# A change to a kernel

A Trainium2 kernel in Tile. Each change is traced through the code before it is run; then its result is given, and at the end why.

## The inputs

From the reference program:

~~~python
D_MODEL = 2048
BATCH = 1
SEQ = 256
DEPTH = 1
MIX_WIDTH = D_MODEL
DIFF_WIDTH = MIX_WIDTH // 2
MLA_WIDTH = MIX_WIDTH - DIFF_WIDTH
DIFF_HEAD_DIM = 64
DIFF_V_DIM = 2 * DIFF_HEAD_DIM
DIFF_HEADS = DIFF_WIDTH // DIFF_V_DIM
DIFF_ROT_DIM = DIFF_HEAD_DIM // 4
ROPE_THETA = 500000.0
LAMBDA_INIT_STD = 0.1
MLA_V_DIM = 128
MLA_HEADS = MLA_WIDTH // MLA_V_DIM
MLA_NOPE_DIM = 128
MLA_ROPE_DIM = 64
MLA_ROPE_THETA = 10000.0
Q_LORA_RANK = D_MODEL // 4
KV_LORA_RANK = D_MODEL // 8
D_FF = 4 * D_MODEL
Q_BLOCK = 128
NORM_EPS = 1e-6
N_MOD = 6
DIFF_Q_COLS = DIFF_HEADS * 2 * DIFF_HEAD_DIM
DIFF_K_COLS = DIFF_HEADS * 2 * DIFF_HEAD_DIM
DIFF_V_COLS = DIFF_HEADS * DIFF_V_DIM
IN_COLS = DIFF_Q_COLS + DIFF_K_COLS + DIFF_V_COLS + Q_LORA_RANK + KV_LORA_RANK + MLA_ROPE_DIM
HEAD_DIM = 64
A_Q_HEADS = 12
A_KV_HEADS = 4
A_GROUP = A_Q_HEADS // A_KV_HEADS
WINDOW = 128
BLOCK = 128
B_HEADS = 12
C_HEADS = 4
C_HEAD_DIM = 128
MEM_TOKENS = 256
N_BRANCHES = 3
EPS = 1e-6
def setup_inputs(seed=0):
    out = dict(first_inputs(seed))
    for name, value in second_inputs(seed + 1).items():
        if name != "x":
            out[name + "_2"] = value
    return out
def setup_inputs(seed=0):
    import zlib
    import numpy as np
    out = dict(_drawn_inputs(seed))
    spreads = {}
    factors = {'g_norm_mix': 8.0,
     'lambda_q1': 46.634,
     'lambda_k1': 64.0,
     'lambda_q2': 8.0,
     'lambda_k2': 8.0,
     'g_diff_sub': 7.286,
     'g_q_a': 8.0,
     'g_kv_a': 8.0,
     'g_norm_ffn': 3.498,
     'g_final': 2.795,
     'norm_gain_2': 7.348,
     'mem_norm_gain_2': 8.0,
     'q_gain_a_2': 8.0,
     'k_gain_a_2': 8.0,
     'sinks_a_2': 64.0,
     'q_gain_b_2': 8.0,
     'k_gain_b_2': 8.0,
     'q_gain_c_2': 8.0,
     'k_gain_c_2': 8.0}
    for name, (base, spread) in spreads.items():
        noise = np.random.default_rng([zlib.crc32(name.encode()), seed]).standard_normal(out[name].shape)
        drawn = base * np.exp(spread * noise) if base else spread * noise
        out[name] = __import__('jax').numpy.asarray(drawn.astype(out[name].dtype))
    for name, factor in factors.items():
        out[name] = (out[name] * factor).astype(out[name].dtype)
    return out
~~~

## The kernel

This version passes the check below. Parts that the changes do not touch are left out, as marked.

~~~python
import math
from contextlib import ExitStack
import numpy as np
import concourse.bass as bass
import concourse.tile as tile
from concourse import mybir
from concourse._compat import with_exitstack
F32 = mybir.dt.float32
F32R = mybir.dt.float32r
I32 = mybir.dt.int32
AF = mybir.ActivationFunctionType
ALU = mybir.AluOpType
AX = mybir.AxisListType
P = 128
T = 256
D = 2048
KT = D // P
EPS = 1e-6
BIG = 1e30
LAMBDA_INIT = 0.8 - 0.6 * float(np.exp(-0.3 * 0))
MLA_H, DIFF_H = 8, 8
A_ORDER = [0, 3, 1, 4, 2, 5, 6, 9, 7, 10, 8, 11]
NG = 4
GK = KT // NG
W_IN_STRIPS = [(512, 2), (320, 2)] + [(512, 2)] * 6
W2_STRIPS = [(512, 2), (512, 2), (268, 2), (512, 2), (512, 2), (512, 2), (384, 2), (384, 2), (512, 2)]
SMALL = {}
_off = 0
for _n, _w in [
    ("c", 16), ("g_mix", 16), ("g_ffn", 16), ("g_final", 16), ("g_norm2", 16), ("g_mem", 16),
    ("b_ada", 96), ("g_q_a", 4), ("g_kv_a", 2), ("g_diff", 1), ("qga", 1), ("kga", 1), ("qgb", 1),
    ("kgb", 1), ("qgc", 1), ("kgc", 1), ("sinks", 12), ("b_forget", 12), ("lam", 256),
]:
    SMALL[_n] = (_off, _w)
    _off += _w
NSMALL = _off
CONST = {}
_off = 0
for _n, _w in [("ident", 128), ("inv", 40), ("tri", 128), ("rel", 384), ("mask", 384)]:
    CONST[_n] = (_off, _w)
    _off += _w
NCONST = _off
def slopes():
    return [float(np.float32(2.0) ** np.float32(-8.0 * h / 12.0)) for h in range(1, 13)]
@with_exitstack
def block_kernel(ctx: ExitStack, tc: tile.TileContext, I: dict, out: bass.AP):
    nc = tc.nc
    PSUM = bass.MemoryType.PSUM
    R = dict(inn=1.2, inn3=0.0, lat=0.8, att=1.3, out=1.1, out2=1.1, mk=1.0, ff1=0.5, ff2=0.5)
    B = dict(raw=5, mraw=4, hi=4, lo=4, u=47, tmp=5, mm=3, sc=2, tp=2, o=1)
    A = dict(memp=1, outp=3, mla=1.0, diff=0.8, a=0.7, b=0.6, fly=8, pl=(0, 2, 3, 5, 6), n1=64, gr=(4, 4, 4, 4), pn=8, pl2=1, ahead=0, mp=8, fm=4, y1=2, y2=1, ml=2, m1=1, wl=6, ya=1, yb=1, yf=1)
    cp = ctx.enter_context(tc.tile_pool(name="cp", bufs=1))
    ring = ctx.enter_context(tc.tile_pool(name="ring", bufs=1))
    up = ctx.enter_context(tc.tile_pool(name="up", bufs=1))
    tp = ctx.enter_context(tc.tile_pool(name="tp", bufs=1))
    pp = ctx.enter_context(tc.tile_pool(name="pp", bufs=1, space=PSUM))
    ctx.enter_context(tc.manual_schedule())
    uid = [0]
    def nm(s):
        uid[0] += 1
        return f"{s}_{uid[0]}"
    def U(shape=(P, 512), dt=F32, s="u"):
        return up.tile(list(shape), dt, tag="u", bufs=B["u"], name=nm(s))
    def small(w, s="s"):
        return tp.tile([P, w], F32, tag="small", bufs=11, name=nm(s), padded_shape=[P, 40])
    def tmp(shape=(P, 256), s="t"):
        return tp.tile(list(shape), F32, tag="tmp", bufs=B["tmp"], name=nm(s))
    def bank(tag):
        return pp.tile([P, 512], F32, tag=tag, bufs=B[tag], name=nm(tag))
    consts = cp.tile([P, CONST["tri"][0]], F32, name="consts")
    late = []
    smalls = cp.tile([P, NSMALL], F32, name="smalls")
    posi = cp.tile([P, 2], I32, name="posi")
    nc.sync.dma_start(smalls, I["smalls"])
    nc.sync.dma_start(posi, I["pos"])
    nc.sync.dma_start(consts, I["consts"][:, 0:CONST["tri"][0]])
    xT = cp.tile([P, KT, T], F32, name="xT")
    for q in range(4):
        nc.sync.dma_start(xT[:, 4 * q:4 * q + 4, :], I["xT"][q].rearrange("p (k t) -> p k t", t=T))
    def C(n):
        o, w = CONST[n]
        if o < CONST["tri"][0]:
            return consts[:, o:o + w]
        o -= CONST["tri"][0]
        return late[0][:, o:o + w]
    def S(n, i=None):
        o, w = SMALL[n]
        return smalls[:, o:o + w] if i is None else smalls[:, o + i:o + i + 1]
    ident = C("ident")
    ones = cp.tile([P, P], F32, name="ones")
    nc.gpsimd.memset(ones, 1.0)
    neghalf = cp.tile([P, 32], F32, name="neghalf")
    nc.gpsimd.memset(neghalf, -0.5)
    def act(out_, in_, func=AF.Copy, **kw):
        return nc.scalar.activation(out_, in_, func, **kw)
    def ts(out_, in_, s1, op0, s2=None, op1=None, eng=None, **kw):
        eng = eng or nc.vector
        if op1 is None:
            return eng.tensor_scalar(out_, in_, s1, None, op0, **kw)
        return eng.tensor_scalar(out_, in_, s1, s2, op0, op1, **kw)
    def tt(out_, a, b, op, eng=None):
        return (eng or nc.vector).tensor_tensor(out_, a, b, op)
    def stt(out_, a, s, b, op0, op1, eng=None):
        return (eng or nc.vector).scalar_tensor_tensor(out_, a, s, b, op0, op1)
    def f(ap):
        return ap.bitcast(F32)
    def split(act_t, v):
        act(act_t[:, 0:T], v)
        tt(act_t[:, T:2 * T], v, f(act_t[:, 0:T]), ALU.subtract)
    def mm(o, a, b, start, stop, **kw):
        return nc.tensor.matmul(o, a, b, start=start, stop=stop, **kw)
    def tr(o, i):
        return nc.tensor.transpose(o, i, ident)
    main = []
    plan = []
    at = dict(dma=0, rdy=0, take=0)
    raws, ready = {}, {}
    slot = [0]
    waiting = []
    heads, flying = [], []
    pace = dict(mod=1.0, head=0.0, until=10**6)
    credit = dict(mod=0.0, head=0.0)
    def prefetch():
        while at["rdy"] < min(len(plan), at["take"] + B["hi"]):
            load()
            src, w, plain = plan[at["rdy"]]
            raw = raws[at["rdy"]]
            if plain:
                ready[at["rdy"]] = raw, None
            else:
                hi = ring.tile([P, 1024], F32R, tag="hi", bufs=B["hi"], name=nm("hi"))
                act(hi[:, :w], raw[:, :w])
                lo = ring.tile([P, 1024], F32R, tag="lo", bufs=B["lo"], name=nm("lo"))
                tt(lo[:, :w], raw[:, :w], f(hi[:, :w]), ALU.subtract)
                ready[at["rdy"]] = hi, lo
                raws.pop(at["rdy"])
            at["rdy"] += 1
        load()
    def load():
        while at["dma"] < len(plan) and len(raws) < B["raw"]:
            src, w, _ = plan[at["dma"]]
            raw = ring.tile([P, 1024], F32, tag="raw", bufs=B["raw"], name=nm("raw"))
            nc.sync.dma_start(raw[:, :w], src)
            raws[at["dma"]] = raw
            at["dma"] += 1
    def take():
        r = ready.pop(at["take"])
        raws.pop(at["take"], None)
        at["take"] += 1
        return r
    def later(n, fn):
        waiting.append((slot[0] + n, fn))
    def end_slot():
        slot[0] += 1
        due = [w for w in waiting if w[0] <= slot[0]]
        for w in due:
            waiting.remove(w)
            w[1]()
        for g in list(flying):
            if next(g, None) is None:
                flying.remove(g)
        if heads and len(flying) < A["fly"]:
            credit["head"] = min(credit["head"] + pace["head"], 2.0)
            while heads and credit["head"] >= 1.0:
                credit["head"] -= 1.0
                g = heads.pop(0)
                if next(g, None) is not None:
                    flying.append(g)
        credit["mod"] += pace["mod"]
        while credit["mod"] >= 1.0:
            credit["mod"] -= 1.0
            if gat["step"] < pace["until"]:
                mod_step()
    def idle(n):
        for _ in range(n):
            end_slot()
    def drain():
        while waiting or heads or flying:
            end_slot()
    def land():
        while heads or flying:
            end_slot()
    def do(fn, *a):
        main.append((None, lambda: fn(*a)))
    def run():
        for chunks, g in main:
            if chunks:
                plan.extend(chunks)
        for chunks, g in main:
            if not chunks:
                g()
                continue
            it = g()
            for _ in chunks:
                prefetch()
                next(it)
                end_slot()
    def at_pace(**kw):
        do(lambda: pace.update(kw))
    def ws(srcs, acts, evac, comb=False, plain=()):
        w = 1024
        def body():
            ps = bank("mm")
            n = len(srcs) * (w // P)
            k = 0
            for c in range(len(srcs)):
                hi, lo = take()
                for j in range(w // P):
                    if c in plain:
                        mm(ps[:, 0:T], hi[:, j * P:(j + 1) * P], acts.plain(k), k == 0, k == n - 1)
                        k += 1
                        continue
                    ws_mm(ps, hi[:, j * P:(j + 1) * P], lo[:, j * P:(j + 1) * P], acts[k], k == 0, k == n - 1, comb)
                    k += 1
                if c == len(srcs) - 1:
                    evac(ps)
                yield 1
        main.append(([(s, w, c in plain) for c, s in enumerate(srcs)], body))
    def ws_mm(ps, wh, wl, a, start, stop, comb):
        if comb:
            mm(ps[:, 0:T], wh, a[:, 0:T], start, False)
            mm(ps[:, 0:T], wh, a[:, T:2 * T], False, False)
            mm(ps[:, 0:T], wl, a[:, 0:T], False, stop)
        else:
            mm(ps[:, 0:2 * T], wh, a, start, stop)
            mm(ps[:, 0:T], wl, a[:, 0:T], False, stop, skip_group_check=True)
    def xs(srcs, kpc, n, acts, evac, plain=()):
        def body():
# ... lines 229 to 231 left out
            for c in range(len(srcs)):
# ... lines 233 to 237 left out
                for j in range(0 if c in plain else kpc):
                    wh, wl = hi[:, j * n:(j + 1) * n], lo[:, j * n:(j + 1) * n]
                    a = acts[k]
                    for t in range(2):
                        ah, al = a[:, t * P:(t + 1) * P], a[:, T + t * P:T + (t + 1) * P]
                        mm(ps[t][:, :n], ah, wh, k == 0, False)
                        mm(ps[t][:, :n], ah, wl, False, False)
                        mm(ps[t][:, :n], al, wh, False, k == last)
                    k += 1
# ... lines 247 to 250 left out
    def halves(ps, out_):
        t = tmp(s="hv")
        act(t, ps[:, T:2 * T])
        tt(out_, ps[:, 0:T], t, ALU.add)
    def rsqrt(out_, ssq, n, w):
        ts(out_, ssq, 1.0 / n, ALU.mult, EPS, ALU.add, eng=nc.gpsimd)
        tt(out_, out_, neghalf[:, :w], ALU.pow, eng=nc.gpsimd)
    def sums(accs):
        ps = bank("tp")
        for t in range(2):
            for i, a in enumerate(accs):
                mm(ps[:, t:t + 1], a[:, t * P:(t + 1) * P], ones[:, 0:1], i == 0, i == len(accs) - 1)
        o = cp.tile([P, 2], F32, name=nm("cols"))
        nc.vector.tensor_copy(o, ps[:, 0:2])
        return o
    def rstd_cols(accs, n=D):
        o = sums(accs)
        rsqrt(o, o, n, 2)
        return o
    def bcast(cols):
        ps = bank("tp")
        for t in range(2):
            mm(ps[:, t * P:(t + 1) * P], cols[:, t:t + 1].to_broadcast([P, P]), ident, True, True)
        o = tp.tile([P, T], F32, tag="rstdb", bufs=2, name=nm("rstdb"))
        act(o, ps[:, :T])
        return o
    silu = cp.tile([P, 16], F32, name="silu")
# ... lines 278 to 281 left out
    silu_row = cp.tile([P, D], F32, tag="late", bufs=1, name="silu_row")
# ... lines 283 to 287 left out
    mod = cp.tile([P, 96], F32, name="mod")
    amod = cp.tile([P, 32], F32, name="amod")
    gsteps = []
    gat = dict(dma=0, step=0)
    graw = {}
    mods, gates = {}, {}
    B0 = SMALL["b_ada"][0]
    GROUPS = [[(sum(sizes[:i]), n) for i, n in enumerate(sizes)] for sizes in (A["gr"], (4, 4, 4, 4))]
    NG = len(GROUPS[0])
    def mod_pair(which, g, gain):
        k0, n = GROUPS[which][g]
        b = 48 * which + k0
        def fin():
            o1 = SMALL[gain][0] + k0
            a = amod[:, 16 * which + k0:16 * which + k0 + n]
            stt(a, mod[:, b + 16:b + 16 + n], 1.0, smalls[:, o1:o1 + n], ALU.add, ALU.mult)
            mods[which, g] = mod[:, b:b + n], a
            if which == 0:
                hacts[g] = mod_acts(0, g, (n - 2, n - 1))
        cols = [b + i for i in range(n)] + [b + 16 + i for i in range(n)]
        gsteps.extend((c, h, fin if (c, h) == (cols[-1], 1) else None) for c in cols for h in range(2))
    def mod_gate(which):
        b = 48 * which + 32
        def fin():
            gates[which] = mod[:, b:b + 16]
        gsteps.extend((b + i, h, fin if (i, h) == (15, 1) else None) for i in range(16) for h in range(2))
    def mod_load():
        while gat["dma"] < min(gat["limit"], gat["step"] + B["mraw"]):
            raw = ring.tile([P, 1024], F32, tag="mraw", bufs=B["mraw"], name=nm("mraw"))
            c, h, _ = gsteps[gat["dma"]]
            nc.sync.dma_start(raw, I["wada"][c, h])
            graw[gat["dma"]] = raw
            gat["dma"] += 1
# ... lines 321 to 325 left out
        raw = graw.pop(i)
# ... lines 327 to 334 left out
    def need(d, key):
        while key not in d:
            mod_step()
        return d[key]
# ... lines 339 to 344 left out
    def qk_norm(o, w, d):
        nh = w // d
        sq = U(s="sq")
        act(sq[:, :w], o[:, :w], AF.Square)
        ss = small(nh)
        o3 = o[:, :w].rearrange("p (h d) -> p h d", d=d)
        def norm():
            nc.vector.tensor_reduce(ss, sq[:, :w].rearrange("p (h d) -> p h d", d=d), AX.X, ALU.add)
            rsqrt(ss, ss, d, nh)
        later(2, norm)
        later(3, lambda: tt(o3, o3, ss.unsqueeze(2).to_broadcast([P, nh, d]), ALU.mult))
    def to_fm(srcs, c0, gain):
        ps = bank("tp")
        for b in range(2):
            for t in range(2):
                tr(ps[:, b * T + t * P:b * T + (t + 1) * P], srcs[t][:, c0 + b * P:c0 + (b + 1) * P])
        o = U(s="fm")
        if gain is None:
            act(o, ps)
        else:
            act(o, ps, AF.Copy, scale=gain)
        return o
    def sq_acc(acc, src, first):
        sq = U(s="sq2")
        act(sq, src, AF.Square)
        if first:
            tt(acc, sq[:, 0:T], sq[:, T:2 * T], ALU.add, eng=nc.gpsimd)
        else:
            tt(acc, acc, sq[:, 0:T], ALU.add, eng=nc.gpsimd)
            tt(acc, acc, sq[:, T:2 * T], ALU.add, eng=nc.gpsimd)
    plains = {}
    def mod_acts(which, g, keep=()):
# ... lines 377 to 382 left out
        for j in range(n):
            o.append(U(dt=F32R, s="hact"))
            act(o[j][:, 0:T], t[j], AF.Identity, bias=sh[:, j:j + 1])
            if j in keep:
                if j == keep[0]:
                    pl = U(s="plain")
                plains[g, j] = pl[:, (j % 2) * T:(j % 2) * T + T]
                act(plains[g, j], t[j], AF.Identity, bias=sh[:, j:j + 1])
        for j in range(n):
            stt(o[j][:, T:], t[j], sh[:, j:j + 1], f(o[j][:, 0:T]), ALU.add, ALU.subtract)
        return o
    posf = cp.tile([P, 2], F32, name="posf")
    cosT = cp.tile([P, 2, 40], F32, name="cosT")
    sinT = cp.tile([P, 2, 40], F32, name="sinT")
    lam = cp.tile([P, 1], F32, name="lam")
    gdiff = cp.tile([P, 1], F32, name="gdiff")
    def tables():
        gp = nc.gpsimd
        gp.tensor_copy(posf, posi)
        TWO_PI = 2.0 * math.pi
# ... lines 403 to 405 left out
        MAGIC = 1.5 * 2**23
        PIF = 3.1415925
# ... lines 408 to 422 left out
    def sines():
        for tab in (sinT, cosT):
            act(tab, tab, AF.Sin)
    def lambdas():
        le = small(2)
        o0, _ = SMALL["lam"]
        for i in range(2):
            lp = tmp((P, 64))
            tt(lp, smalls[:, o0 + 128 * i:o0 + 128 * i + 64], smalls[:, o0 + 128 * i + 64:o0 + 128 * i + 128], ALU.mult)
            nc.vector.tensor_reduce(le[:, i:i + 1], lp, AX.X, ALU.add)
        act(le, le, AF.Exp)
        tt(lam, le[:, 1:2], le[:, 0:1], ALU.subtract)
        ts(lam, lam, -LAMBDA_INIT, ALU.add)
        ts(gdiff, S("g_diff"), 1.0 - LAMBDA_INIT, ALU.mult)
# ... lines 437 to 452 left out
    PLAIN = [(g, s) for g in range(NG) for s in A["pl"] if g < NG - 1 or s < 2]
    class Late:
        def __init__(self, fn, plain=None):
            self.fn = fn
            self.fp = plain
        def __getitem__(self, i):
            return self.fn()[i]
        def plain(self, i):
            return self.fp(i)
    def in_strip(g, s):
# ... lines 463 to 465 left out
        def evac(ps):
            for t in range(2):
                if g == 0:
                    proj[s, t] = U(s="proj")
                    act(proj[s, t][:, :n], ps[t][:, :n])
                elif (2 * s + t) * A["pn"] % 16 < A["pn"]:
                    p = U(s="part")
                    act(p[:, :n], ps[t][:, :n])
                    later(A["pl2"], lambda p=p, t=t: tt(proj[s, t][:, :n], p[:, :n], proj[s, t][:, :n], ALU.add, eng=nc.gpsimd))
                else:
                    tt(proj[s, t][:, :n], ps[t][:, :n], proj[s, t][:, :n], ALU.add)
# ... lines 477 to 481 left out
    def x_norm():
# ... lines 483 to 494 left out
        rx = cp.tile([P, 2], F32, name="rx")
# ... lines 496 to 512 left out
    for g in range(NG):
        do(lambda g=g: need(hacts, g))
        if g == NG - 1:
            at_pace(mod=R["inn3"], until=10**6)
        else:
            k0, n = GROUPS[0][g + 1]
            at_pace(mod=R["inn"] * n / GROUPS[0][g][1], until=4 * (k0 + n) + A["ahead"])
        for s in range(8 if g < NG - 1 else 2):
            in_strip(g, s)
    cqs = cp.tile([P, 4], F32, name="cqs")
# ... lines 523 to 540 left out
    def lat_act(s, k, gcol):
        ps = bank("tp")
        for t in range(2):
            tr(ps[:, t * P:(t + 1) * P], proj[s, t][:, k * P:(k + 1) * P])
        a = U(dt=F32R, s="lact")
        act(a[:, 0:T], ps[:, :T], AF.Copy, scale=gcol)
        stt(a[:, T:], ps[:, :T], gcol, f(a[:, 0:T]), ALU.mult, ALU.subtract)
        return a
    ckv, cq = [], []
    def lat_acts():
        later(4, lambda: cq.extend(lat_act(0, k, S("g_q_a", k)) for k in range(2)))
        later(5, lambda: cq.extend(lat_act(0, k, S("g_q_a", k)) for k in range(2, 4)))
        later(6, lambda: ckv.extend(lat_act(1, k, S("g_kv_a", k)) for k in range(2)))
        later(7, rope_keys)
    def rope_keys():
        ps = bank("tp")
        for t in range(2):
            tr(ps[:, t * P:(t + 1) * P], krd[t])
        krT[0] = U((P, T), s="krT")
        act(krT[0], ps[:, :T])
    qr, qrT, vm = [], [], []
    qnT, knT = {}, {}
    def qr_evac(ps):
        for t in range(2):
            o = U(s="qr")
            act(o, ps[t])
            rope(o.rearrange("p (h d) -> p h d", d=64), 8, 32, t, 0, nc.vector)
            qr.append(o)
# ... lines 569 to 583 left out
    def kn_chunk(h2):
        lat_chunk(I["wkvb_k"][h2], knT, ckv, 4 * h2, 2)
    def qn_chunk(h2):
        lat_chunk(I["wqb_n"][h2], qnT, cq, 2 * h2, 4)
    def v_chunk(s):
        def evac(ps):
            vs = []
            for t in range(2):
                o = U(s="vm")
                act(o, ps[t])
                vs.append(o)
            vm.append(vs)
        xs([I["wkvb_v"][s]], 2, 512, ckv, evac)
    def maxes(sc, scale):
        m = small(2)
        nc.vector.tensor_reduce(m, sc.rearrange("p (q k) -> p q k", k=T), AX.X, ALU.max, negate=True)
        ts(m, m, scale, ALU.mult)
        return m
    def exps(sc, scale, m):
        e = U(s="e")
        sm = small(2)
        for q in range(2):
            act(e[:, q * T:(q + 1) * T], sc[:, q * T:(q + 1) * T], AF.Exp, scale=scale, bias=m[:, q:q + 1],
                accum_out=sm[:, q:q + 1])
        return e, sm
    def pT(e):
        ps = bank("tp")
        for k in range(2):
            for q in range(2):
                tr(ps[:, k * T + q * P:k * T + (q + 1) * P], e[:, q * T + k * P:q * T + (k + 1) * P])
        o = U(s="pT")
        act(o, ps)
        return o
    def full_att(parts, scale, v, vc, done):
# ... lines 618 to 626 left out
        for q in range(2):
            ts(e[:, q * T:(q + 1) * T], e[:, q * T:(q + 1) * T], r[:, q:q + 1], ALU.mult)
        for _ in range(A["yf"]):
            yield 1
        pt = pT(e)
# ... lines 632 to 641 left out
        def done(o):
            a = U(dt=F32R, s="mix")
            t = tmp(s="om")
            act(t, o[:, :T])
            act(a[:, 0:T], t)
            def low():
                tt(a[:, T:], t, f(a[:, 0:T]), ALU.subtract)
                mix[8 + h] = a
            later(1, low)
        yield from full_att([(qnT[h], knT[h]), (qr_, krT[0][r0:r0 + 64, :])], 192 ** -0.5, vm[h // 4], (h % 4) * P, done)
    dqT, dkT = {}, {}
    def diff_rope(s):
        for t in range(2):
            rope(proj[s, t].rearrange("p (h d) -> p h d", d=64), 8, 8, t, 32, nc.gpsimd)
    def diff_fm(s):
        dst, h0 = (dqT, 4 * (s - 2)) if s < 4 else (dkT, 4 * (s - 4))
        for b in range(2):
            o = to_fm([proj[s, 0], proj[s, 1]], 256 * b, None)
            for i in range(2):
                dst[h0 + 2 * b + i] = o[:, i * T:(i + 1) * T]
    def diff_head(h):
# ... lines 663 to 675 left out
        for q in range(2):
            sl = slice(q * T, (q + 1) * T)
            ts(e0[:, sl], e0[:, sl], r0[:, q:q + 1], ALU.mult)
            stt(e0[:, sl], e1[:, sl], r1[:, q:q + 1], e0[:, sl], ALU.mult, ALU.add)
        for _ in range(A["y1"]):
            yield 1
        pt = pT(e0)
# ... lines 683 to 698 left out
        for q in range(2):
            ts(o[:, q * P:(q + 1) * P], o[:, q * P:(q + 1) * P], ss[:, q:q + 1], ALU.mult)
        for _ in range(A["y2"]):
            yield 1
        ps = bank("tp")
# ... lines 704 to 709 left out
        p = mixp[h // 2][:, (h % 2) * T:(h % 2) * T + T]
        act(p, ps[:, :T], AF.Copy, scale=gdiff)
        def low():
            tt(a[:, T:], p, f(a[:, 0:T]), ALU.subtract)
            mix[h] = a
        later(1, low)
    def resid(ps, gate, k):
        stt(xT[:, k, :], ps[:, 0:T], gate[:, k:k + 1], xT[:, k, :], ALU.mult, ALU.add)
        stt(xT[:, k, :], ps[:, T:2 * T], gate[:, k:k + 1], xT[:, k, :], ALU.mult, ALU.add)
    def sumsq(accs, src, k, scale=None):
        kw = {} if scale is None else {"scale": scale}
        if k in (0, KT - 1):
            accs.append(tp.tile([P, T], F32, tag="accs", bufs=3, name=nm("acc")))
            act(accs[-1], src, AF.Square, **kw)
        else:
            t = tmp(s="sqs")
            act(t, src, AF.Square, **kw)
            tt(accs[0], accs[0], t, ALU.add, eng=nc.gpsimd)
    macts, memr = [], []
    memacc = cp.tile([P, T], F32, name="memacc")
    def mem_prep():
        raws_ = {}
        first = not memr
        macts.clear()
        if first and A["memp"]:
            for q in range(9):
                if q < 8:
                    raws_[q] = U(s="mem")
                    nc.sync.dma_start(raws_[q], I["memT"][q])
                if q:
                    raw = raws_[q - 1]
                    sq_acc(memacc, raw, q == 1)
                    for j in range(2):
                        act(raw[:, j * T:(j + 1) * T], raw[:, j * T:(j + 1) * T], AF.Copy,
                            scale=S("g_mem", 2 * q - 2 + j))
                        macts.append(raw[:, j * T:(j + 1) * T])
                yield 1
            return
        n = A["ml"]
        for q in range(9 + n):
            if q < 8:
                raws_[q] = U(s="mem")
                nc.sync.dma_start(raws_[q], I["memT"][q])
            if n <= q < 8 + n:
                for j in range(2):
                    a = U(dt=F32R, s="mact")
                    act(a[:, 0:T], raws_[q - n][:, j * T:(j + 1) * T], AF.Copy, scale=S("g_mem", 2 * (q - n) + j))
                    macts.append(a)
                if first:
                    sq_acc(memacc, raws_[q - n], q == n)
            if q > n:
                raw = raws_.pop(q - n - 1)
                for j in range(2):
                    k = 2 * (q - n - 1) + j
                    stt(macts[k][:, T:], raw[:, j * T:(j + 1) * T], S("g_mem", k), f(macts[k][:, 0:T]), ALU.mult,
                        ALU.subtract)
            yield 1
    mkT, mv = [], []
    def mem_strip(s):
        def evac(ps):
            kn = []
            for t in range(2):
                o = U(s="mkv")
                act(o, ps[t], AF.Copy, scale=memr[0][:, t:t + 1])
                if s == 0:
                    kn.append(o)
                    qk_norm(o, 512, P)
                else:
                    mv.append(o)
            if s == 0:
                later(7, lambda: mkT.extend([to_fm(kn, 0, S("kgc")), to_fm(kn, 256, S("kgc"))]))
        xs([I["wmem"][s, i] for i in range(8)], 2, 512, Late(lambda: macts, lambda k: macts[k]), evac,
           range(8) if s == 0 and A["memp"] else ())
    do(lat_norm)
    at_pace(mod=R["lat"])
    do(lat_acts)
    for s in (2, 4, 6):
        in_strip(NG - 1, s)
    do(lambda: [diff_rope(s) for s in (2, 4)])
    xs([I["wqb_r"][i] for i in range(2)], 2, 512, cq, qr_evac)
    kn_chunk(0)
    qn_chunk(0)
    v_chunk(0)
    do(lambda: qrT.extend([to_fm(qr, 0, None), to_fm(qr, 256, None)]))
    do(lambda: heads.extend([mla_head(h) for h in range(8)]))
    at_pace(head=A["mla"], mod=R["att"])
    qn_chunk(1)
    kn_chunk(1)
    do(diff_fm, 2)
    qn_chunk(2)
    v_chunk(1)
    do(diff_fm, 4)
    qn_chunk(3)
    do(lambda: heads.extend([diff_head(h) for h in range(4)]))
    in_strip(NG - 1, 3)
    do(lambda: later(2, lambda: diff_rope(3)))
    in_strip(NG - 1, 5)
    do(lambda: later(2, lambda: diff_rope(5)))
    do(lambda: later(A["fm"], lambda: diff_fm(3)))
    do(lambda: later(A["fm"] + 1, lambda: diff_fm(5)))
    in_strip(NG - 1, 7)
    do(lambda: later(A["fm"] + 1, lambda: heads.extend([diff_head(h) for h in range(4, 8)])))
    at_pace(head=A["diff"], mod=R["out"])
    half = {}
    def wait_heads(n):
        while sum(m is None for m in mix[8:]) > 0:
            end_slot()
    do(wait_heads, 0)
    def store_half(nb):
        def evac(ps):
            if nb % 2 == 0:
                half[nb // 2] = U(s="half")
            act(half[nb // 2][:, (nb % 2) * T:(nb % 2) * T + T], ps[:, :T])
        return evac
    for nb in range(16):
        if nb == A["mp"]:
            do(lambda: heads.append(mem_prep()))
        ws([I["wout"][nb, 1]], Late(lambda: mix[8:]), store_half(nb), True)
    do(drain)
    do(need, gates, 0)
    at_pace(mod=R["out2"])
    if A["mp"] > 15:
        do(lambda: heads.append(mem_prep()))
    at_pace(head=1.0)
    acc1 = []
    def add_half(nb):
        def evac(ps):
            h = half[nb // 2][:, (nb % 2) * T:(nb % 2) * T + T]
            tt(h, ps[:, :T], h, ALU.add)
            stt(xT[:, nb, :], h, gates[0][:, nb:nb + 1], xT[:, nb, :], ALU.mult, ALU.add)
            later(1 if nb == KT - 1 else 2, lambda: sumsq(acc1, xT[:, nb, :], nb))
        return evac
    for nb in range(16):
        ws([I["wout"][nb, 0]], Late(lambda: mix, lambda k: mixp[k // 2][:, (k % 2) * T:(k % 2) * T + T]), add_half(nb), True,
           (0,) if A["outp"] and nb % A["outp"] == A["outp"] - 1 else ())
    facts = []
    def f_acts(gs):
        for g in gs:
            need(mods, (1, g))
            facts.extend(mod_acts(1, g))
    def ff_norm():
        r = rstd_cols(acc1)
        def fin():
            rb[0] = bcast(r)
            later(1, lambda: f_acts([0, 1]))
        later(1, fin)
    do(lambda: later(2, ff_norm))
    do(lambda: later(4, lambda: memr.append(rstd_cols([memacc]))))
    at_pace(mod=R["mk"])
    mem_strip(0)
    def wait_facts(n):
        while len(facts) < n:
            end_slot()
    do(wait_facts, 8)
    at_pace(mod=R["ff1"])
    hid = {}
    def hid_at(i):
        return hid[i // 2][:, (i % 2) * T:(i % 2) * T + T]
    def ff1_half(i):
        def evac(ps):
            if i % 2 == 0:
                hid[i // 2] = U(s="hid")
            act(hid_at(i), ps[:, 0:T])
        ws([I["wff1"][i, 0]], facts, evac, True)
    def ff1_rest(i, full):
        def evac(ps):
            if full and i % 2 == 0:
                hid[i // 2] = U(s="hid")
            h = hid_at(i)
            if full:
                act(h, ps[:, 0:T], AF.Relu)
                act(h, h, AF.Square)
                return
            tt(h, ps[:, 0:T], h, ALU.add)
            def relu2():
                act(h, h, AF.Relu)
                act(h, h, AF.Square)
            later(2, relu2)
        if full:
            ws([I["wff1"][i, 0], I["wff1"][i, 1]], facts, evac, True)
        else:
            ws([I["wff1"][i, 1]], Late(lambda: facts[8:]), evac, True)
    N1 = A["n1"]
    for i in range(N1):
        if i == N1 - 1:
            do(f_acts, [2, 3])
        ff1_half(i)
    for i in range(64):
        ff1_rest(i, i >= N1)
    do(need, gates, 1)
    def late_consts():
        late.append(cp.tile([P, NCONST - CONST["tri"][0]], F32, tag="late", bufs=1, name="late", padded_shape=[P, D]))
        nc.sync.dma_start(late[0], I["consts"][:, CONST["tri"][0]:])
    do(late_consts)
    aa = {}
    def ff_acts(q, ks):
        for k in ks:
            a = U(dt=F32R, s="ffa")
            split(a, hid_at(16 * q + k))
            aa[q, k] = a
    gg = cp.tile([P, 16], F32, name="gg")
    acc1b, acc2 = [], []
    do(lambda: tt(gg, S("g_final"), S("g_norm2"), ALU.mult))
    at_pace(head=0.5)
    do(ff_acts, 0, range(16))
    for q in range(4):
        for nb in range(16):
            def evac(ps, q=q, nb=nb):
                resid(ps, gates[1], nb)
                if q == 3:
                    def squares():
                        sumsq(acc1b, xT[:, nb, :], nb)
                        sumsq(acc2, xT[:, nb, :], nb, S("g_final", nb))
                    later(2, lambda: mk_hn(nb))
                    later(2, squares)
            if q < 3 and nb == 13:
                do(ff_acts, q + 1, range(6))
            ws([I["wff2"][q, nb, 0], I["wff2"][q, nb, 1]], Late(lambda q=q: [aa[q, k] for k in range(16)]), evac)
        if q < 3:
            do(ff_acts, q + 1, range(6, 16))
    hn, rbs = [], []
    r2 = cp.tile([P, 2], F32, name="r2")
    def mk_hn(k):
        a = U(dt=F32R, s="hn")
        act(a[:, 0:T], xT[:, k, :], AF.Copy, scale=gg[:, k:k + 1])
        hn.append(a)
        later(2, lambda: stt(a[:, T:], xT[:, k, :], gg[:, k:k + 1], f(a[:, 0:T]), ALU.mult, ALU.subtract))
    def norm2():
        r1, s2 = rstd_cols(acc1b), sums(acc2)
        tt(r2, s2, r1, ALU.mult)
        tt(r2, r2, r1, ALU.mult)
        rsqrt(r2, r2, D, 2)
        tt(r2, r2, r1, ALU.mult)
        later(2, lambda: rbs.extend([bcast(r1), bcast(r2)]))
    def x2_block(k):
        stt(xT[:, k, :], xT[:, k, :], S("g_final", k), rbs[0], ALU.mult, ALU.mult)
    do(lambda: later(4, norm2))
    def strip2(s, evac):
        n, kpc = W2_STRIPS[s]
        key, i = {512: ("w2a", [0, 1, 3, 4, 5, 8]), 268: ("w2b", [2]), 384: ("w2c", [6, 7])}[n]
        i = i.index(s)
        xs([I[key][i, c] for c in range(8)], kpc, n, hn, evac)
    def win_norm(s, d, fms):
        def evac(ps):
            qn = [U(s="qn"), U(s="qn")]
            for t in range(2):
                act(qn[t], ps[t], AF.Copy, scale=r2[:, t:t + 1])
            for t in range(2):
                qk_norm(qn[t], 512, d)
            later(A["wl"] if s == 1 else 5, lambda: [dst.append(to_fm(qn, c, g)) for dst, c, g in fms])
        strip2(s, evac)
    qaT, kaT, qcT, qbT, kbT = [], [], [], [], []
    va = []
    fb = cp.tile([P, 2, 12], F32, name="fb")
    lf = cp.tile([P, 2, 12], F32, name="lf")
    cq8 = cp.tile([P, 2, 12], F32, name="cq8")
    ckT = cp.tile([12, T], F32, name="ckT")
    SEG = ((0, P), (P, 3 * P))
    SL = slopes()
    sc64 = 64 ** -0.5
    def va_evac(ps):
        vv = U(s="va")
        for t in range(2):
            va.append(vv[:, t * T:(t + 1) * T])
            act(va[t], ps[t][:, :256], AF.Copy, scale=r2[:, t:t + 1])
            stt(fb[:, t, :], ps[t][:, 256:268], r2[:, t:t + 1], S("b_forget"), ALU.mult, ALU.add)
    win_norm(0, 64, [(qaT, 0, S("qga")), (qaT, 256, S("qga"))])
    if A["m1"]:
        do(lambda: heads.append(mem_prep()))
        at_pace(head=1.0)
    win_norm(1, 64, [(qaT, 0, S("qga")), (kaT, 256, S("kga"))])
    if not A["m1"]:
        do(lambda: heads.append(mem_prep()))
        at_pace(head=1.0)
    strip2(2, va_evac)
    win_norm(8, P, [(qcT, 0, S("qgc")), (qcT, 256, S("qgc"))])
    yo = {}
    pair_o = {}
    def tri_rest(e, v, vc, h, done):
        ps = bank("tp")
        for b in range(3):
            tr(ps[:, b * P:(b + 1) * P], e[:, b * P:(b + 1) * P])
        pt = U(s="pt3")
        act(pt[:, 0:3 * P], ps[:, 0:3 * P])
        yield 1
        i = h % 2
        if i == 0:
            pair_o[0] = bank("o")
        o, r0 = pair_o[0], 64 * i
        mm(o[r0:r0 + 64, 0:T], v[0][:, vc:vc + 64], pt[:, 0:T], True, True)
        mm(o[r0:r0 + 64, P:T], v[1][:, vc:vc + 64], pt[:, T:3 * P], False, True, skip_group_check=True)
        if i:
            done(o)
    def y_tile(b):
        if b // 2 not in yo:
            yo[b // 2] = U(s="yo")
        return yo[b // 2][:, (b % 2) * T:(b % 2) * T + T]
    def a_head(n):
        pr, r0 = n // 2, 64 * (n % 2)
        h = A_ORDER[n]
        qT = qaT[pr // 2][r0:r0 + 64, (pr % 2) * T:(pr % 2) * T + T]
        kb = (h // 3) // 2
        sc = bank("sc")
        mm(sc[:, 0:P], qT[:, 0:P], kaT[0][r0:r0 + 64, kb * T:kb * T + P], True, True)
        mm(sc[:, P:3 * P], qT[:, P:T], kaT[0][r0:r0 + 64, kb * T:kb * T + T], True, True)
        e = U(s="ea")
        stt(e[:, 0:3 * P], C("rel"), -SL[h] / sc64, sc[:, 0:3 * P], ALU.mult, ALU.add)
        m, sm, sk = small(2), small(2), small(2)
        for q, (a0, a1) in enumerate(SEG):
            nc.vector.tensor_reduce(m[:, q:q + 1], e[:, a0:a1], AX.X, ALU.max)
        ts(m, m, sc64, ALU.mult, S("sinks", h), ALU.max)
        ts(sk, m, -1.0, ALU.mult, S("sinks", h), ALU.add)
        ts(m, m, -1.0, ALU.mult)
        yield 1
        for q, (a0, a1) in enumerate(SEG):
            act(e[:, a0:a1], e[:, a0:a1], AF.Exp, scale=sc64, bias=m[:, q:q + 1], accum_out=sm[:, q:q + 1])
        act(sk, sk, AF.Exp)
        yield 1
        tt(sm, sm, sk, ALU.add)
        nc.vector.reciprocal(sm, sm)
        for q, (a0, a1) in enumerate(SEG):
            ts(e[:, a0:a1], e[:, a0:a1], sm[:, q:q + 1], ALU.mult)
        yield 1
        for _ in range(A["ya"]):
            yield 1
        yield from tri_rest(e, va, (h // 3) * 64, n, lambda o: act(y_tile(pr), o[:, :T]))
    def c_head(h):
        sl = slice((h % 2) * T, (h % 2) * T + T)
        yield from full_att([(qcT[h // 2][:, sl], mkT[h // 2][:, sl])], P ** -0.5, mv, h * P,
                            lambda o: act(y_tile(12 + h), o[:, :T]))
    def forget():
        fbf, lff = fb.rearrange("p t h -> p (t h)"), lf.rearrange("p t h -> p (t h)")
        u, w, l = small(24), small(24), small(24)
        stt(u, fbf, -1.0, fbf, ALU.mult, ALU.min)
        act(u, u, AF.Exp)
        ts(w, u, 1.0, ALU.add)
        act(l, w, AF.Ln)
        stt(u, w, -1.0, u, ALU.add, ALU.subtract)
        nc.vector.reciprocal(w, w)
        tt(u, u, w, ALU.mult)
        tt(l, l, u, ALU.subtract)
        stt(lff, fbf, 0.0, l, ALU.min, ALU.subtract)
    def forget2():
        tri = C("tri")
        ps = bank("tp")
        mm(ps[:, 0:12], tri, lf[:, 0, :], True, True)
        mm(ps[:, 16:28], ones, lf[:, 0, :], True, False)
        mm(ps[:, 16:28], tri, lf[:, 1, :], False, True)
        for t in range(2):
            ts(cq8[:, t, :], ps[:, 16 * t:16 * t + 12], 1.0 / sc64, ALU.mult)
        ps = bank("tp")
        mm(ps[:12, 0:P], lf[:, 0, :], tri, True, True)
        mm(ps[:12, P:T], lf[:, 0, :], ones, True, False)
        mm(ps[:12, P:T], lf[:, 1, :], tri, False, True)
        ts(ckT, ps[:12, 0:T], -1.0 / sc64, ALU.mult)
    vb = [[], []]
    def b_head(h):
        pr, r0 = h // 2, 64 * (h % 2)
        qT = qbT[pr // 2][r0:r0 + 64, (pr % 2) * T:(pr % 2) * T + T]
        kT = kbT[pr // 2][r0:r0 + 64, (pr % 2) * T:(pr % 2) * T + T]
        sc = bank("sc")
        sel = consts[0:12, h:h + 1].to_broadcast([12, P])
        mm(sc[:, 0:P], qT[:, 0:P], kT[:, 0:P], True, False)
        mm(sc[:, 0:P], sel, ckT[:, 0:P], False, True)
        mm(sc[:, P:3 * P], qT[:, P:T], kT, True, False)
        mm(sc[:, P:3 * P], sel, ckT, False, True)
        e = U(s="eb")
        m, sm = small(2), small(2)
        for q, (a0, a1) in enumerate(SEG):
            stt(e[:, a0:a1], sc[:, a0:a1], cq8[:, q, h:h + 1], C("mask")[:, a0:a1], ALU.add, ALU.add)
            nc.vector.tensor_reduce(m[:, q:q + 1], e[:, a0:a1], AX.X, ALU.max)
        ts(m, m, -sc64, ALU.mult)
        yield 1
        for q, (a0, a1) in enumerate(SEG):
            act(e[:, a0:a1], e[:, a0:a1], AF.Exp, scale=sc64, bias=m[:, q:q + 1], accum_out=sm[:, q:q + 1])
        yield 1
        nc.vector.reciprocal(sm, sm)
        for q, (a0, a1) in enumerate(SEG):
            ts(e[:, a0:a1], e[:, a0:a1], sm[:, q:q + 1], ALU.mult)
        yield 1
        for _ in range(A["yb"]):
            yield 1
        yield from tri_rest(e, vb[h // 6], (h % 6) * 64, h, lambda o: act(y_tile(6 + pr), o[:, :T]))
    at_pace(head=A["a"])
    do(forget)
    do(lambda: later(6, lambda: heads.extend([a_head(n) for n in range(12)] + [c_head(h) for h in range(4)])))
    mem_strip(1)
    do(lambda: later(3, forget2))
    win_norm(3, 64, [(qbT, 0, S("qgb")), (qbT, 256, S("qgb"))])
    win_norm(4, 64, [(qbT, 0, S("qgb")), (kbT, 256, S("kgb"))])
    win_norm(5, 64, [(kbT, 0, S("kgb")), (kbT, 256, S("kgb"))])
    for s in range(2):
        def evac(ps, s=s):
            for t in range(2):
                o = U(s="vb")
                act(o[:, :384], ps[t][:, :384], AF.Copy, scale=r2[:, t:t + 1])
                vb[s].append(o)
        strip2(6 + s, evac)
    do(lambda: heads.extend([b_head(h) for h in range(12)]))
    at_pace(head=A["b"])
    zt, ya = {}, {}
    def y_acts(b):
        z, y = zt[b], yo[b]
        tt(y, y, z, ALU.mult)
        a = []
        def high():
            for i in range(2):
                a.append(U(dt=F32R, s="ya"))
                act(a[i][:, 0:T], y[:, i * T:(i + 1) * T])
        def low():
            for i in range(2):
                tt(a[i][:, T:], y[:, i * T:(i + 1) * T], f(a[i][:, 0:T]), ALU.subtract)
                ya[2 * b + i] = a[i]
        later(2, lambda: act(z, z, AF.Sigmoid))
        later(3, lambda: tt(y, y, z, ALU.mult))
        later(4, high)
        later(5, low)
    for n, nb in enumerate(list(range(6)) + list(range(12, 16)) + list(range(6, 12))):
        def evac(ps, nb=nb):
            if nb % 2 == 0:
                zt[nb // 2] = U(s="z")
            z = zt[nb // 2][:, (nb % 2) * T:(nb % 2) * T + T]
            halves(ps, z)
            tt(z, z, rbs[1], ALU.mult)
            if nb % 2 and not 6 <= nb < 12:
                later(2, lambda: y_acts(nb // 2))
        ws([I["wz"][nb, 0], I["wz"][nb, 1]], hn, evac)
        if n >= 12:
            do(lambda n=n: [x2_block(k) for k in range(4 * n - 48, 4 * n - 44)])
    do(land)
    do(lambda: [later(1 + i // 2, lambda i=i: y_acts(3 + i)) for i in range(3)])
    yt = []
    BR = ((0, 6), (6, 12), (12, 16))
    gs = {}
    def gate(nb, b):
        def evac(ps):
            g = tp.tile([P, T], F32, tag="g", bufs=3, name=nm("g"))
            halves(ps, g)
            tt(g, g, rbs[1], ALU.mult)
            later(2, lambda: act(g, g, AF.Sigmoid))
            gs[nb, b] = g
        ws([I["wg"][nb, b, 0], I["wg"][nb, b, 1]], hn, evac)
    def branch(nb):
        def body():
            ps = None
            for c in range(2):
                hi, lo = take()
                for k in range(8 * c, 8 * c + 8):
                    b = 0 if k < 6 else 1 if k < 12 else 2
                    k0, k1 = BR[b]
                    if k == k0:
                        ps = bank("mm")
                    j = (k % 8) * P
                    ws_mm(ps, hi[:, j:j + P], lo[:, j:j + P], ya[k], k == k0, k == k1 - 1, False)
                    if k == k1 - 1:
                        u = tmp(s="ub")
                        halves(ps, u)
                        tt(gs[nb, b], gs[nb, b], u, ALU.mult)
                        if b:
                            tt(gs[nb, 0], gs[nb, 0], gs[nb, b], ALU.add)
                if c:
                    a = U(dt=F32R, s="yt")
                    split(a, gs[nb, 0])
                    yt.append(a)
                yield 1
        main.append(([(I["wbr"][nb, c], 1024, False) for c in range(2)], body))
    for nb in range(16):
        for b in range(3):
            gate(nb, b)
        branch(nb)
    for nb in range(16):
        def evac(ps, nb=nb):
            o = tmp(s="out")
            tt(o, ps[:, 0:T], xT[:, nb, :], ALU.add)
            tt(o, ps[:, T:2 * T], o, ALU.add)
            nc.sync.dma_start(out[nb], o)
        ws([I["wout2"][nb, 0], I["wout2"][nb, 1]], yt, evac)
    run()
def _ws(w):
    k, n = w.shape
    kc = min(8, k // P)
    return np.ascontiguousarray(
        w.reshape(k // (kc * P), kc, P, n // P, P).transpose(3, 0, 2, 1, 4).reshape(n // P, k // (kc * P), P, kc * P))
def _xs(w, n, kpc):
    k, nn = w.shape
    return np.ascontiguousarray(
        w.reshape(k // (kpc * P), kpc, P, nn // n, n).transpose(3, 0, 2, 1, 4).reshape(nn // n, k // (kpc * P), P, kpc * n))
def _cols(v):
    return np.asarray(v).reshape(-1, P).T
def _rep(v):
    v = np.asarray(v).reshape(1, -1)
    return np.broadcast_to(v, (P, v.shape[1]))
def _fm(x, n):
    return np.ascontiguousarray(x.T.reshape(KT // n, n, P, T).transpose(0, 2, 1, 3).reshape(KT // n, P, n * T))
def _constants():
    c = np.zeros((P, NCONST), np.float32)
    def put(n, v):
        o, w = CONST[n]
        c[:, o:o + w] = v
    put("ident", np.eye(P))
    i = np.arange(P)
    put("tri", (i[:, None] <= i[None, :]))
    d = (i[:, None] - i[None, :]).astype(np.float32)
    cur = np.where(d >= 0, d, BIG)
    prev = np.where(d + P < P, d + P, BIG)
    put("rel", np.concatenate([cur, prev, cur], 1))
    m = np.where(d >= 0, 0.0, -BIG)
    put("mask", np.concatenate([m, np.zeros_like(m), m], 1))
    f32 = np.float32
    def inv(dim, theta):
        e = np.arange(0, dim, 2, dtype=f32) / f32(dim)
        return (f32(1.0) / np.power(f32(theta), e).astype(f32)).astype(f32)
    put("inv", np.concatenate([inv(64, 10000.0), inv(16, 500000.0)])[None, :])
    return c
def pack(i):
    g = {k: np.asarray(v) for k, v in i.items()}
    A = {}
    sm = np.zeros((P, NSMALL), np.float32)
    def put(n, v):
        o, w = SMALL[n]
        sm[:, o:o + w] = v
    put("c", _cols(g["c"][0]))
    put("g_mix", _cols(g["g_norm_mix"][0]))
    put("g_ffn", _cols(g["g_norm_ffn"][0]))
    put("g_final", _cols(g["g_final"]))
    put("g_norm2", _cols(g["norm_gain_2"][0]))
    put("g_mem", _cols(g["mem_norm_gain_2"][0]))
    put("b_ada", _cols(g["b_ada"][0]))
    put("g_q_a", _cols(g["g_q_a"][0]))
    put("g_kv_a", _cols(g["g_kv_a"][0]))
    put("g_diff", _cols(g["g_diff_sub"][0]))
    for n, s in (("qga", "q_gain_a_2"), ("kga", "k_gain_a_2"), ("qgb", "q_gain_b_2"), ("kgb", "k_gain_b_2")):
        put(n, np.concatenate([g[s][0], g[s][0]])[:, None])
    put("qgc", _cols(g["q_gain_c_2"][0]))
    put("kgc", _cols(g["k_gain_c_2"][0]))
    put("sinks", _rep(g["sinks_a_2"][0]))
    put("b_forget", _rep(g["b_forget_2"][0]))
    put("lam", _rep(np.concatenate([g[n][0] for n in ("lambda_q1", "lambda_k1", "lambda_q2", "lambda_k2")])))
# ... lines 1248 to 1273 left out
    def perm(w, axis):
        s = list(w.shape)
        s[axis:axis + 1] = [12, 64]
        return np.take(w.reshape(s), A_ORDER, axis=axis).reshape(w.shape)
# ... lines 1278 to 1285 left out
def build(shapes):
    import concourse.bacc as bacc
    nc = bacc.Bacc("TRN2", target_bir_lowering=False, num_devices=1)
    I = {}
    for n, (shape, dt) in shapes.items():
        I[n] = nc.dram_tensor(f"in_{n}", shape, dt, kind="ExternalInput").ap()
    out = nc.dram_tensor("out", (16, P, T), F32, kind="ExternalOutput").ap()
    with tile.TileContext(nc) as tc:
        block_kernel(tc, I, out)
    return nc
def kernel(**inputs):
    from concourse.bass_utils import run_bass_kernel_spmd
    A = pack(inputs)
    nc = build({n: (a.shape, mybir.dt.from_np(a.dtype)) for n, a in A.items()})
    r = run_bass_kernel_spmd(nc, [{f"in_{n}": a for n, a in A.items()}], core_ids=[0])
    o = r.results[0]["out"]
    return np.ascontiguousarray(o.reshape(D, T).T).reshape(1, T, D)
~~~

## The check

Each version is built for the chip and then run in the instruction-level simulator with its race detector on. The run must end, and the outputs must be finite and agree with the reference within bounds. A version can fail by a data race, a semaphore race, a deadlock, NaN or inf, wrong values, a read of memory that it has not written, or a refusal by the build. The simulator fills memory that was never written with NaN and refuses most reads of bytes that still belong to an earlier tile. Tile gives a tile its slot at its first write; tiles of one tag take their slots in the order in which the code first writes them, while other ready work may be reordered; a deadlock over slots is found when the kernel is built.

## Change 1, to the kernel above

~~~diff
--- before.py
+++ after.py
@@ -46,9 +46,9 @@
 def block_kernel(ctx: ExitStack, tc: tile.TileContext, I: dict, out: bass.AP):
     nc = tc.nc
     PSUM = bass.MemoryType.PSUM
-    R = dict(inn=1.2, inn3=0.0, lat=0.8, att=1.3, out=1.1, out2=1.1, mk=1.0, ff1=0.5, ff2=0.5)
+    R = dict(inn=1.2, inn3=0.0, lat=0.8, att=1.3, out=1.1, out2=1.0, mk=1.0, ff1=0.5, ff2=0.5)
     B = dict(raw=5, mraw=4, hi=4, lo=4, u=47, tmp=5, mm=3, sc=2, tp=2, o=1)
-    A = dict(memp=1, outp=3, mla=1.0, diff=0.8, a=0.7, b=0.6, fly=8, pl=(0, 2, 3, 5, 6), n1=64, gr=(4, 4, 4, 4), pn=8, pl2=1, ahead=0, mp=8, fm=4, y1=2, y2=1, ml=2, m1=1, wl=6, ya=1, yb=1, yf=1)
+    A = dict(memp=0, outp=3, mla=1.0, diff=0.8, a=0.7, b=0.6, fly=8, pl=(0, 2, 3, 5, 6), n1=64, gr=(4, 4, 4, 4), pn=8, pl2=1, ahead=0, mp=6, fm=4, y1=2, y2=1, ml=2, m1=1, wl=6, ya=1, yb=1, yf=1, mv0=1, f2=3)
     cp = ctx.enter_context(tc.tile_pool(name="cp", bufs=1))
     ring = ctx.enter_context(tc.tile_pool(name="ring", bufs=1))
     up = ctx.enter_context(tc.tile_pool(name="up", bufs=1))
@@ -857,6 +857,8 @@
     do(lambda: later(4, lambda: memr.append(rstd_cols([memacc]))))
     at_pace(mod=R["mk"])
     mem_strip(0)
+    if A["mv0"]:
+        mem_strip(1)
     def wait_facts(n):
         while len(facts) < n:
             end_slot()
@@ -974,11 +976,13 @@
             act(va[t], ps[t][:, :256], AF.Copy, scale=r2[:, t:t + 1])
             stt(fb[:, t, :], ps[t][:, 256:268], r2[:, t:t + 1], S("b_forget"), ALU.mult, ALU.add)
     win_norm(0, 64, [(qaT, 0, S("qga")), (qaT, 256, S("qga"))])
-    if A["m1"]:
+    if A["mv0"]:
+        at_pace(head=1.0)
+    elif A["m1"]:
         do(lambda: heads.append(mem_prep()))
         at_pace(head=1.0)
     win_norm(1, 64, [(qaT, 0, S("qga")), (kaT, 256, S("kga"))])
-    if not A["m1"]:
+    if not A["m1"] and not A["mv0"]:
         do(lambda: heads.append(mem_prep()))
         at_pace(head=1.0)
     strip2(2, va_evac)
@@ -1093,8 +1097,9 @@
     at_pace(head=A["a"])
     do(forget)
     do(lambda: later(6, lambda: heads.extend([a_head(n) for n in range(12)] + [c_head(h) for h in range(4)])))
-    mem_strip(1)
-    do(lambda: later(3, forget2))
+    if not A["mv0"]:
+        mem_strip(1)
+    do(lambda: later(A["f2"], forget2))
     win_norm(3, 64, [(qbT, 0, S("qgb")), (qbT, 256, S("qgb"))])
     win_norm(4, 64, [(qbT, 0, S("qgb")), (kbT, 256, S("kgb"))])
     win_norm(5, 64, [(kbT, 0, S("kgb")), (kbT, 256, S("kgb"))])
~~~

### Trace

1. The hunks, in diff order.
 - `R["out2"]` goes from 1.1 to 1.0: the rate of `mod_step` during the second `wout` pass.
 - `A`: `memp` 1→0, `mp` 8→6, new keys `mv0=1`, `f2=3`. `memp=0` sends the first `mem_prep` down the split path (16 F32R `mact` tiles of tag `u`) and empties the `plain` range of `mem_strip(0)`.
 - `mem_strip(1)` now follows `mem_strip(0)`, before the feed-forward part. It makes two `mkv` tiles (tag `u`) and uses `mm` banks.
 - The second `mem_prep` is no longer queued around `win_norm(1, ...)`.
 - The late `mem_strip(1)` is gone, and `forget2` is delayed by `A["f2"]` = 3, as before.

2. `out2`. `need(gates, 0)` is called before this pace begins, and `f_acts` calls `need(mods, (1, g))`, which steps until the key exists. A slower pace can only move steps later. `mod_step` is partly left out, but the `while key not in d` loop covers the value.

3. Split `mem_prep`, values. `first = not memr` is true, `n = 2`, q runs 0..10. At q=2 raw 0 gives `macts[0..1]` high halves; at q=3 `stt(macts[k][:, T:], ...)` with k=0,1 fills the low halves. At q=9 raw 7 gives `macts[14..15]`; at q=10 their low halves. `sq_acc(memacc, raws_[q - n], q == n)` initializes at q=2. `do(drain)` runs the generator to its end before the second `wout` pass. Is `memacc` complete before `rstd_cols([memacc])`? Yes: that call comes after the drain and Tile orders the read.

4. Split `mem_strip(0)`. With `plain=()` each chunk has hi and lo; kpc=2, n=512, k reaches 15, and `acts[k]` slices `T + t*P` up to 512 of a 512-wide tile. `memr[0]` is read in the evac at the eighth slot and appended by `later(4, ...)`. In bounds and in time.

5. Slots of tag `u` (47) during `mem_prep`. By the drain, the persistent tiles are `mix` 16, `mixp` 4 (h//2 for 8 heads), `half` 8: 28. At q=9 there are 16 `mact`, raws 6 and 7, and one `sq2`: 19. The total is 47. Could a diff head still hold tiles then? `diff_head` is partly left out. By the printed paces its last head is popped one slot before `mem_prep`, and q=9 comes some nine slots after that. It appears to fit with nothing to spare.

6. `mem_strip(1)` placement. `macts` still holds the 16 split tiles, since nothing clears it before another `mem_prep`. The evac appends to `mv` two tiles; `c_head` reads `mv` later through `full_att`. The weights `I["wmem"][1, i]` are appended to the plan in main's order. Data is right. Those two tiles now live through the whole feed-forward part, alongside the two `mkT` tiles: 4 instead of 2.

7. Does the feed-forward part have two spare slots? At `f_acts([2, 3])`, before `ff1_half(63)`: `hid` 32, facts 8, `mkT` 2, `mv` 2 = 44, and 8 more are wanted. The unchanged version wanted 50 there too, so waiting was already needed: the release comes from the matmuls of i=63. Their weights were readied by `prefetch` before chunk 62 (up to take+4), so TensorE can run them while ScalarE waits. This closes, provided the `need` calls find their keys, which about 31 steps at pace 0.5 make likely.

8. `ff_acts(0, range(16))`. The 32 `hid` tiles plus 4 give 36 once the facts have been released by already issued matmuls. Sixteen `ffa` tiles are added while 8 `hid` tiles are released: 44 at the end, with no stop.

9. `if q < 3 and nb == 13: do(ff_acts, q + 1, range(6))`, with q=0. Base: `hid` 24, `aa[0, *]` 16, `mkT` 2, `mv` 2 = 44. k=0: 45. k=1: 46, then `hid[8]` is released: 45. k=2: 46. k=3: 47, then `hid[9]` goes: 46. k=4: 47. k=5: a 48th tile is wanted. Its partner `hid[10]` is read by that same split, so it cannot be released first. Before the change the base was 42 and k=5 made 46.

10. Who can release a slot for k=5? `mkT` and `mv` are read only by `c_head`, far later. `hid[11..31]` are read by later splits. `aa[0, k]` is read by every `nb` up to 15 through `[aa[q, k] for k in range(16)]`. So the first release needs the matmuls of nb=15, chunks 30 and 31 of this q.

11. Can nb=15 run while the first write for k=5 waits? That write is `act(act_t[:, 0:T], v)` on ScalarE. The weights need `act(hi[:, :w], raw[:, :w])` on ScalarE too. The last `prefetch` before the `do` ran ahead of chunk 25 with take=25, so chunks 25..28 are ready. Chunk 29 (second half of nb=14) gets its `hi` in the `prefetch` before chunk 26, which the code writes after `ff_acts`. The Trainium skill's PSUM page says ScalarE and VectorE queues are strict FIFO. In written order, chunk 29's `hi` stands behind the waiting act, the act waits for nb=15, and nb=15 waits for chunk 29. VectorE stops likewise: the k=5 `tt` of `split` precedes the `resid` of nb=13.

12. Could the order be changed to avoid this cycle? The slot wait does not forbid other ready work from being placed first; the tag `hi` is a different tag and its write could be moved ahead. The kernel enters `tc.manual_schedule()`, which suggests written order on each engine, and no printed line says that ScalarE work is hoisted. That is the uncertainty. q=1 has 8 fewer `hid` tiles and does not meet the limit.

13. The removed late strip. `c_head` needs `mkT`, `mv`, `qcT`, and `win_norm(8, ...)` appends `qcT` five slots after its evac, before the twelve `a_head` entries have been popped at 0.7. `forget2` reads `lf`, written by `do(forget)` earlier in the code. `b_head` comes after several strips. No missing producer.

14. Ranking. Values, indices and producers hold. The fault met first is slots of tag `u`: two longer-lived `mv` tiles push the sixth early `ffa` tile to a 48th slot, with its release behind ScalarE work written after it. With written order per engine this is a cycle that the build would find; with hoisting it would survive. The forecast is a deadlock at build.

Verdict before the run: it deadlocks (chance of passing: 36 in 100).

### Result

The version deadlocked.

~~~text
DeadlockException: Deadlock detected!
Tile raw_1805_9787 (needed by I-9788, InstDMACopy from kernel.py::143) is waiting for a slot of tag 'raw' of pool 'ring' (bufs=5); all of that tag's slots are held by raw_1782_9651, raw_1785_9675, raw_1789_9698, raw_1792_9722, raw_1796_9745.
Tile ffa_1802_9780 (needed by I-9781, InstActivation from kernel.py::95) is waiting for a slot of tag 'u' of pool 'up' (bufs=47); all of that tag's slots are held by ffa_1690_9104, ffa_1691_9107, ffa_1692_9110, ffa_1693_9113, ffa_1694_9116, ffa_1695_9119, ffa_1696_9122, ffa_1697_9125, ffa_1698_9128, ffa_1699_9131, ffa_1700_9134, ffa_1701_9137, ffa_1702_9140, ffa_1703_9143, ffa_1704_9146, ffa_1705_9149, ffa_1797_9765, ffa_1798_9768, ffa_1799_9771, ffa_1800_9774, ffa_1801_9777, fm_1070_4605, fm_1072_4612, hid_1188_5375, hid_1198_5443, hid_1208_5511, hid_1218_5579, hid_1228_5647, hid_1238_5715, h [cut]
If the tiles on a line above must be live at the same time, raise bufs= for their tag or give some of them another tag.
  line 1304, in kernel: nc = build({n: (a.shape, mybir.dt.from_np(a.dtype)) for n, a in A.items()})
  line 1298, in build: with tile.TileContext(nc) as tc:
~~~

## Trying a fix

Steps 9 to 11 found it: `ffa_1802_9780` is k=5, behind `ffa_1690` to `ffa_1705` (`aa[0, *]`) and `ffa_1797` to `ffa_1801` (k=0..4). The `u` list is cut. The early batch must stop at five tiles, with the sixth deferred past nb=15.

~~~diff
--- before.py
+++ after.py
@@ -926,8 +926,8 @@
                     later(2, squares)
             if q < 3 and nb == 13:
-                do(ff_acts, q + 1, range(6))
+                do(ff_acts, q + 1, range(5))
             ws([I["wff2"][q, nb, 0], I["wff2"][q, nb, 1]], Late(lambda q=q: [aa[q, k] for k in range(16)]), evac)
         if q < 3:
-            do(ff_acts, q + 1, range(6, 16))
+            do(ff_acts, q + 1, range(5, 16))
     hn, rbs = [], []
     r2 = cp.tile([P, 2], F32, name="r2")
~~~

For q=0 the early batch ends at 47 of 47, and the loop writes no other tile of tag `u` before nb=15 ends. The k=5 write then follows every matmul and weight write that frees `aa[0, *]`. All sixteen keys are still made once. The remaining risk is a hidden fault later: the a and c heads now overlap the strips of `win_norm` eight slots earlier, but their tile counts appear to stay below 47. Chance of passing: 85 in 100.

The patched version passed the check.

The run confirms that five early tiles fit; it was not a run on a chip. The patch cures the fault. "The early batch must stop at five tiles" should read at most five. "deferred past nb=15" is later than needed: by written order, k=5 could likely stand just before nb=15, with chunk 30's weights ready. For each q below 3 the sixth split loses its early place, though q=1 and q=2 had room.

## Why change 1 failed

The rule is slot arithmetic joined to written order: a write that waits for a slot must not stand, on its engine, ahead of work that the release needs. It comes from `bufs`, the code's order under `tc.manual_schedule()` and the build's refusal. Before the change `mv` was filled only after the feed-forward part, so the sixth early write needed no release from nb=15.

On a chip. The build stops while the instructions are being ordered, so no program exists and nothing reaches a chip.

The trace in hindsight. The forecast was right, and steps 9 to 11 decided it. Two steps are off without touching the verdict. Step 5 counts all 16 `mix` tiles at the drain, but the second `wout` pass takes one source of eight blocks and so reads only `mix[0]` to `mix[7]`. The last readers of `mix[8:]` are the matmuls of nb=15 in the first pass, written before q=9 is reached, so the total of 47 there is 8 too high. Step 10 asks for chunks 30 and 31, but `aa[0, 0]` to `aa[0, 7]` have their last readers in chunk 30, so the first release needs chunk 30 alone, which still stands behind chunk 29. The result settles step 12's doubt: the later `hi` work did not get ahead of the waiting `act`. Step 5 rested partly on left-out `diff_head`, and step 7 on left-out `mod_step`; both places come earlier in the code and the patched version gets through them. The trace named no second fault, and the run of the patched version showed none.

To carry over. When a change makes tiles live through a later stretch of a shared tag, recount that tag at each place where tiles are made early, and check whether the next release depends on work written after the blocked write on the same engine.
